# A change to a kernel

A Trainium2 kernel in Tile. Each change is traced through the code before it is run; then its result is given, and at the end why.

## The inputs

From the reference program:

~~~python
D_MODEL = 1024
BATCH = 1
SEQ = 1024
DEPTH = 1
MIX_WIDTH = D_MODEL
POOL_WIDTH = D_MODEL // 4
POOL_WINDOWS = (2, 4, 8, 16)
POOL_GROUP = POOL_WIDTH // len(POOL_WINDOWS)
HEAD_DIM = 64
ATTN_WIDTH = MIX_WIDTH - POOL_WIDTH
N_HEADS = ATTN_WIDTH // HEAD_DIM
DILATED_CONFIGS = ((128, 1), (512, 4), (2048, 16))
BLOCK = 128
ROPE_THETA = 10000.0
IN_WIDTH = POOL_WIDTH + 3 * ATTN_WIDTH
_FF_RAW = -(-8 * D_MODEL // 3)
D_FF = ((_FF_RAW + 255) // 256) * 256
EPS = 1e-6
kernel_name = "hybrid_pool_dilated_attn_block"
_drawn_inputs = setup_inputs
def setup_inputs(seed: int = 0) -> dict:
    key = jax.random.key(seed)
    ks = jax.random.split(key, 13)
    f32 = jnp.float32
    nrm = lambda k, shape, s: jax.random.normal(k, shape, f32) * s
    return {
        "x": jax.random.normal(ks[0], (BATCH, SEQ, D_MODEL), f32),
        "ln_pre_mix": 1.0 + nrm(ks[1], (DEPTH, D_MODEL), 0.05),
        "w_in": nrm(ks[2], (DEPTH, D_MODEL, IN_WIDTH), D_MODEL ** -0.5),
        "w_pool": nrm(ks[3], (DEPTH, len(POOL_WINDOWS), POOL_GROUP, POOL_GROUP), POOL_GROUP ** -0.5),
        "pool_scale": 1.0 + nrm(ks[4], (DEPTH, POOL_WIDTH), 0.1),
        "w_out": nrm(ks[5], (DEPTH, MIX_WIDTH, D_MODEL), MIX_WIDTH ** -0.5),
        "ln_post_mix": 1.0 + nrm(ks[6], (DEPTH, D_MODEL), 0.05),
        "ln_pre_ffn": 1.0 + nrm(ks[7], (DEPTH, D_MODEL), 0.05),
        "w_gate": nrm(ks[8], (DEPTH, D_MODEL, D_FF), D_MODEL ** -0.5),
        "w_up": nrm(ks[9], (DEPTH, D_MODEL, D_FF), D_MODEL ** -0.5),
        "w_down": nrm(ks[10], (DEPTH, D_FF, D_MODEL), D_FF ** -0.5),
        "ln_post_ffn": 1.0 + nrm(ks[11], (DEPTH, D_MODEL), 0.05),
    }
def setup_inputs(seed=0):
    import zlib
    import numpy as np
    out = dict(_drawn_inputs(seed))
    spreads = {}
    factors = {}
    for name, (base, spread) in spreads.items():
        noise = np.random.default_rng([zlib.crc32(name.encode()), seed]).standard_normal(out[name].shape)
        drawn = base * np.exp(spread * noise) if base else spread * noise
        out[name] = __import__('jax').numpy.asarray(drawn.astype(out[name].dtype))
    for name, factor in factors.items():
        out[name] = (out[name] * factor).astype(out[name].dtype)
    return out
~~~

## The kernel

This version passes the check below.

~~~python
from contextlib import ExitStack
import numpy as np
import concourse.bass as bass
import concourse.tile as tile
from concourse import mybir
from concourse._compat import with_exitstack
F32 = mybir.dt.float32
F32R = mybir.dt.float32r
AF = mybir.ActivationFunctionType
ALU = mybir.AluOpType
PSUM = bass.MemoryType.PSUM
DRAM = bass.MemoryType.DRAM
P = 128
T = 1024
D = 1024
NK = 8
NPAIR = 6
NF = 22
EPS = 1e-6
PPB = 8
PTB = 2
FWB = 5
S_END = 0.5
M_AT = 0.65
W_AT = 0.7
ON_DVE = ((0, 1),)
SWAP16 = [(i + 16) % 32 for i in range(32)]
def view(ap, offset, dims):
    return bass.AP(tensor=ap.tensor, offset=ap.offset + offset, ap=[list(ap.ap[0])] + [list(d) for d in dims])
@with_exitstack
def hybrid_block(ctx: ExitStack, tc: tile.TileContext, xT, w_in, w_pool, w_out, w_gate, w_up, w_down,
                 g1, g2, g3, g4, pscale, cost, sint, maskA, maskB, quadA, quadB, lsel, ident, perm, pinv, pinv0, out):
    nc = tc.nc
    mm = nc.tensor.matmul
    const = ctx.enter_context(tc.tile_pool(name="const", bufs=1))
    wpool = ctx.enter_context(tc.tile_pool(name="wpool", bufs=1))
    small = ctx.enter_context(tc.tile_pool(name="small", bufs=3))
    dram = ctx.enter_context(tc.tile_pool(name="dram", bufs=1, space=DRAM))
    psum = ctx.enter_context(tc.tile_pool(name="psum", bufs=2, space=PSUM))
    def bank(tag):
        return psum.tile([P, 512], F32, name="ps_" + tag, tag=tag)
    mixd = dram.tile([NK, P, T], F32, name="mixd")
    x1d = dram.tile([NK, P, T], F32, name="x1d")
    def cload(src, shape, name, pool=None):
        t = (pool or const).tile(shape, F32, name=name)
        nc.sync.dma_start(t, src)
        return t
    def raw_tile(src):
        r = wpool.tile([P, 1024], F32, name="wraw", tag="wraw", bufs=2)
        nc.sync.dma_start(r if len(src.ap) == 2 else r.rearrange("p (k m) -> p k m", k=NK), src)
        return r
    def split(dst, src, eng):
        nc.scalar.activation(dst[:, 0], src, AF.Copy)
        eng.tensor_tensor(dst[:, 1], src, dst[:, 0].bitcast(F32), ALU.subtract)
    def wtile(src, eng=None, pool=None, tag="whl", bufs=2):
        r = raw_tile(src)
        w = (pool or wpool).tile([P, 2, 1024], F32R, name=tag, tag=tag, bufs=bufs)
        split(w, r, eng or nc.gpsimd)
        return w
    PASSES = ((0, 0), (0, 1), (1, 0))
    half = const.tile([P, 1], F32, name="half")
    nc.vector.memset(half, -0.5)
    def rsqrt_mean(ssq, n, name):
        v = small.tile([P, n], F32, name=name + "v")
        nc.vector.tensor_scalar(v, ssq, 1.0 / D, EPS, op0=ALU.mult, op1=ALU.add)
        r = small.tile([P, n], F32, name=name + "r")
        nc.gpsimd.tensor_tensor(r, v, half.to_broadcast([P, n]), ALU.pow)
        return r
    xgp = ctx.enter_context(tc.tile_pool(name="xg", bufs=1, side="right"))
    right, left = ExitStack(), ExitStack()
    con1 = left.enter_context(tc.tile_pool(name="con1", bufs=1))
    att = left.enter_context(tc.tile_pool(name="att", bufs=2))
    qkp = right.enter_context(tc.tile_pool(name="qkp", bufs=1, side="right"))
    def slot(k, shape, dt, name):
        return xgp.tile(shape, dt, name=name, tag="xk%d" % k)
    g1s = cload(g1, [P, NK], "g1s", con1)
    g2s, g3s, g4s = (cload(g, [P, NK], "g%ds" % (n + 2)) for n, g in enumerate((g2, g3, g4)))
    idt = cload(ident, [P, P], "idt")
    ones = const.tile([P, 1], F32, name="ones")
    nc.vector.memset(ones, 1.0)
    xk = [slot(k, [P, 2, T], F32R, "x%d" % k) for k in range(NK)]
    sq = qkp.tile([P, T], F32, name="sq", tag="vT", bufs=1)
    w0 = []
    acc0 = {}
    for i, tag in enumerate(("s", "t")):
        for h in range(2):
            acc0[i, h] = bank(tag)
    def first(i, k):
        for a, b in PASSES:
            for h in range(2):
                mm(acc0[i, h], w0[i][:, a, k * P:(k + 1) * P], xk[k][:, b, h * 512:(h + 1) * 512],
                   start=(k == 0 and a + b == 0), stop=(k == NK - 1 and a == 1))
    def load_x(k):
        r = att.tile([P, T], F32, name="xraw", tag="pp", bufs=PPB)
        nc.sync.dma_start(r, xT[:, k])
        nc.scalar.activation(xk[k][:, 0], r, AF.Copy, scale=g1s[:, k:k + 1])
        nc.vector.scalar_tensor_tensor(xk[k][:, 1], r, g1s[:, k:k + 1], xk[k][:, 0].bitcast(F32),
                                       op0=ALU.mult, op1=ALU.subtract)
        return r
    def square(k, r):
        if k == 0:
            nc.scalar.activation(sq, r, AF.Square)
        else:
            nc.scalar.activation(r, r, AF.Square)
            nc.vector.tensor_tensor(sq, sq, r, ALU.add)
    xr0 = []
    for k in range(NK):
        xr0.append(load_x(k))
        if k < 2:
            w0.append(wtile(w_in[k], nc.gpsimd))
            for kk in range(k + 1):
                first(k, kk)
        if k < NK - 1:
            for i in range(min(k, 2)):
                first(i, k)
            square(k, xr0[k])
    square(NK - 1, xr0[NK - 1])
    cosr = cload(cost, [P, T], "cosr", con1)
    sinr = cload(sint, [P, T], "sinr", con1)
    mA = cload(maskA, [P, 256], "mA", con1)
    mB = cload(maskB, [P, 256], "mB", con1)
    qd = [cload(quadA, [P, 4], "qdA", con1), cload(quadB, [P, 4], "qdB", con1)]
    ls = [cload(lsel[i], [P, P], "ls%d" % i, con1) for i in range(2)]
    pmt = cload(perm, [P, P], "pmt", con1)
    sp = bank("o")
    for c in range(NK):
        mm(sp[:, c:c + 1], sq[:, c * P:(c + 1) * P], ones, start=True, stop=True)
        o = 512 * (c // 4)
        mm(sp[:, NK + c:NK + c + 1], sq[:, o + c % 4:o + 512:4], ones, start=True, stop=True)
    rstd = rsqrt_mean(sp[:, :2 * NK], 2 * NK, "n1")
    for i in range(2):
        first(i, NK - 1)
    def rstd_rows(rb):
        for h in range(2):
            pb = bank("o")
            for c in range(4):
                nc.tensor.transpose(pb[:, c * P:(c + 1) * P], rstd[:, 4 * h + c:4 * h + c + 1].to_broadcast([P, P]),
                                    idt)
            nc.scalar.activation(rb[:, h * 512:(h + 1) * 512], pb, AF.Copy)
    rb = att.tile([P, T], F32, name="rb", tag="pp", bufs=PPB)
    rstd_rows(rb)
    for h in range(2):
        sl = slice(h * 512, (h + 1) * 512)
        nc.vector.tensor_tensor(cosr[:, sl], cosr[:, sl], rb[:, sl], ALU.mult)
        nc.vector.tensor_tensor(sinr[:, sl], sinr[:, sl], rb[:, sl], ALU.mult)
    NAT = [[P, 4], [1, 32]]
    def rope(ps, h, dst, cls, eng=nc.gpsimd):
        sl = slice(h * 512, (h + 1) * 512)
        s = qkp.tile([P, 512], F32, name="rsw", tag="rsw", bufs=1)
        nc.vector.stream_shuffle(s, ps, SWAP16)
        c = qkp.tile([P, 512], F32, name="rco", tag="rco", bufs=1)
        nc.vector.tensor_tensor(c, ps, cosr[:, sl], ALU.mult)
        eng.tensor_tensor(s, s, sinr[:, sl], ALU.mult)
        eng.tensor_tensor(c, c, s, ALU.add)
        if cls:
            src = c.rearrange("p (j r) -> p r j", r=4)
            d = dst.rearrange("p a (r j) -> p a r j", r=4)[:, :, :, h * P:(h + 1) * P]
            for a in range(2):
                own, oth = slice(64 * a, 64 * a + 64), slice(64 - 64 * a, 128 - 64 * a)
                nc.scalar.activation(d[own, a], src[own], AF.Copy)
                nc.vector.tensor_tensor(d[oth, a], src[own], d[own, a].bitcast(F32), ALU.subtract)
        else:
            hi, lo = dst
            for a in range(2):
                own, oth = slice(64 * a, 64 * a + 64), slice(64 - 64 * a, 128 - 64 * a)
                nc.scalar.activation(hi[own, a], c[own], AF.Copy)
                nc.vector.tensor_copy(hi[oth, a], c[own])
                nc.vector.tensor_tensor(lo[own], c[own], hi[own, a].bitcast(F32), ALU.subtract)
    class Pair:
        pass
    def proj_half(mt, h, state, done):
        box = {}
        def step(k):
            if k == 0:
                if h == 0:
                    state["w%d" % mt] = wtile(w_in[mt], None, *((qkp, "k") if mt == 2 else ()))
                box["ps"] = bank("pj")
            w = state["w%d" % mt]
            for a, b in PASSES:
                mm(box["ps"], w[:, a, k * P:(k + 1) * P], xk[k][:, b, h * 512:(h + 1) * 512],
                   start=(k == 0 and a + b == 0), stop=(k == NK - 1 and a == 1))
            if k == NK - 1:
                done(box["ps"])
        return [lambda k=k: step(k) for k in range(NK)]
    def new_q(pr, h):
        pr.q[h] = (qkp.tile([P, 2, 512], F32R, name="qh", tag="qh", bufs=3),
                   qkp.tile([P, 512], F32R, name="ql", tag="ql", bufs=3))
        return pr.q[h]
    def q_half(pr, h):
        return proj_half(3 * pr.p, h, pr.st, lambda ps: rope(ps, h, new_q(pr, h), False))
    def k_half(pr, h):
        def done(ps):
            if h == 0:
                pr.k = qkp.tile([P, 2, T], F32R, name="k", tag="k", bufs=2)
            rope(ps, h, pr.k, True)
        return proj_half(3 * pr.p + 1, h, pr.st, done)
    def v_done(pr, h, ps):
        if h == 0:
            pr.vT = qkp.tile([P, T], F32, name="vT", tag="vT", bufs=1)
        sl = slice(h * 512, (h + 1) * 512)
        nc.scalar.activation(pr.vT[:, sl], ps, AF.Copy)
    def v_half(pr, h):
        return proj_half(3 * pr.p + 2, h, pr.st, lambda ps: v_done(pr, h, ps))
    def v_turn(pr):
        pr.v = {}
        def step(nat, h):
            if h == 0:
                pr.v[nat] = att.tile([P, 2, NK, P], F32R, name="v%d" % nat, tag="v%d" % nat, bufs=1)
            dst = pr.v[nat]
            t = bank("t")
            for j in range(4):
                src = (pr.vT[:, h * 512 + j:(h + 1) * 512:4] if nat
                       else pr.vT[:, h * 512 + j * P:h * 512 + (j + 1) * P])
                nc.tensor.transpose(t[:, j * P:(j + 1) * P], src, idt)
            for j in range(4):
                sc = rstd[:, NK * nat + 4 * h + j:NK * nat + 4 * h + j + 1]
                tj = t[:, j * P:(j + 1) * P]
                hi = dst[:, 0, 4 * h + j]
                nc.scalar.activation(hi, tj, AF.Copy, scale=sc)
                nc.vector.scalar_tensor_tensor(dst[:, 1, 4 * h + j], tj, sc, hi.bitcast(F32),
                                               op0=ALU.mult, op1=ALU.subtract)
        return [lambda n=n, h=h: step(n, h) for n, h in ((1, 0), (0, 0), (1, 1), (0, 1))]
    def narrow(side, h, j):
        return h == 0 and (side == 1 or j == 0)
    def scores(pr, h):
        un = pr.un[h] = Pair()
        un.sx = small.tile([P, 2, 2, 4, 2, 2], F32, name="sx", tag="sx")
        un.pp = {}
        def step(hd, side, jj):
            rows = slice(hd * 64, hd * 64 + 64)
            if jj == 0:
                un.pp[hd, side] = att.tile([P, 4, 256], F32, name="pp", tag="pp", bufs=PPB)
            pt = un.pp[hd, side]
            sx = un.sx
            q, kc = pr.q[h], pr.k
            s = bank("s")
            for j in (2 * jj, 2 * jj + 1):
                so = s[:, (j % 2) * 256:(j % 2) * 256 + 256]
                qb = 4 * h + j
                lo = 128 if narrow(side, h, j) else 0
                qs = slice(j * P, (j + 1) * P) if side == 0 else slice(j, 512, 4)
                for n, (lhs, kk) in enumerate(((q[0][:, hd, qs], kc[:, hd]), (q[1][rows, qs], kc[rows, hd]))):
                    rhs = (view(kk, 32 * max(qb - 1, 0), [[256, 4], [1, 64]]) if side == 0
                           else kk[:, j * 256:(j + 1) * 256])
                    mm(so, lhs, rhs, start=(n == 0), stop=(n == 1))
            for j in (2 * jj, 2 * jj + 1):
                so = s[:, (j % 2) * 256:(j % 2) * 256 + 256]
                lo = 128 if narrow(side, h, j) else 0
                if side == 0:
                    nb = 1 if lo else 2
                    so4 = so.rearrange("p (r b i) -> p r b i", r=4, b=2)[:, :, :nb]
                    mk4 = mA.rearrange("p (r b i) -> p r b i", r=4, b=2)[:, :, 2 - nb:]
                    po4 = pt[:, j, lo:].rearrange("p (b i r) -> p r b i", r=4, b=nb)
                    if lo:
                        so4, mk4, po4 = so4[:, :, 0], mk4[:, :, 0], po4[:, :, 0]
                else:
                    so4, mk4, po4 = so[:, :256 - lo], mB[:, lo:], pt[:, j, lo:]
                nc.vector.tensor_tensor_reduce(
                    po4, so4, mk4, op0=ALU.add, op1=ALU.min, scale=-0.125,
                    scalar=3e38, accum_out=sx[:, 0, side, j, hd, 0:1])
                nc.scalar.activation(pt[:, j, lo:], pt[:, j, lo:], AF.Exp,
                                     bias=sx[:, 0, side, j, hd, 0:1], scale=-1.0,
                                     accum_out=sx[:, 0, side, j, hd, 1:2])
        return [lambda a=a: step(*a) for a in [(hd, sd, jj) for hd in range(2) for sd in (1, 0) for jj in range(2)]]
    def merge(pr, h):
        un = pr.un[h]
        sx = un.sx
        ex = small.tile([P, 2, 4, 4, 4], F32, name="ex", tag="ex", bufs=2)
        own = sx[:, 0].rearrange("p s j a b -> p s j (a b)")
        e = bank("o")
        for sd in range(2):
            nc.vector.tensor_tensor(ex[:, sd], own[:, 1 - sd][:, None].to_broadcast([P, 4, 4, 4]),
                                    qd[1 - sd][:, :, None, None].to_broadcast([P, 4, 4, 4]), ALU.mult)
            mm(e[:, sd * 64:sd * 64 + 64], ls[sd], ex[:, sd].rearrange("p a b c -> p (a b c)"), start=True, stop=True)
        ev = e[:, :128].rearrange("p (s a b c) -> p s a c b", s=2, a=4, b=4)
        em = small.tile([P, 2, 4, 4, 4], F32, name="em", tag="em", bufs=2)
        for sd in range(2):
            nc.vector.tensor_tensor(em[:, sd], ev[:, sd], qd[sd][:, None, None, :].to_broadcast([P, 4, 4, 4]), ALU.mult)
        nc.vector.tensor_reduce(sx[:, 1].rearrange("p s j a b -> p (s j a b)"),
                                em.rearrange("p s a c b -> p (s a c) b"), op=ALU.add, axis=mybir.AxisListType.X)
        sv = sx.rearrange("p o s j a b -> p o (s j a) b")
        nm = small.tile([P, 16], F32, name="nm", tag="nm")
        nc.vector.tensor_tensor(nm, sv[:, 0, :, 0], sv[:, 1, :, 0], ALU.min)
        dd = small.tile([P, 2, 16], F32, name="dd", tag="dd")
        nc.vector.tensor_tensor(dd, nm[:, None].to_broadcast([P, 2, 16]), sv[:, :, :, 0], ALU.subtract)
        nc.scalar.activation(dd, dd, AF.Exp)
        de = small.tile([P, 2, 16], F32, name="de", tag="de")
        nc.vector.tensor_tensor(de, dd, sv[:, :, :, 1], ALU.mult)
        nc.vector.tensor_tensor(nm, de[:, 0], de[:, 1], ALU.add)
        nc.vector.reciprocal(nm, nm)
        wv = small.tile([P, 2, 4, 2], F32, name="wv", tag="wv")
        nc.vector.tensor_tensor(wv.rearrange("p s j a -> p (s j a)"), nm, dd[:, 0], ALU.mult)
        un.wv = wv
    def weigh(pr, h):
        un = pr.un[h]
        def step(hd, side, j):
            lo = 128 if narrow(side, h, j) else 0
            pv = un.pp[hd, side][:, j, lo:]
            if (hd, side) in ON_DVE:
                nc.vector.tensor_scalar(pv, pv, un.wv[:, side, j, hd:hd + 1], None, op0=ALU.mult)
            else:
                nc.gpsimd.tensor_scalar(pv, pv, un.wv[:, side, j, hd:hd + 1], 1.0, op0=ALU.mult, op1=ALU.mult)
        return [lambda a=(hd, side, j): step(*a) for hd in range(2) for side in (1, 0) for j in range(4)]
    GROUPS = ([[(1, r, r, 1) for r in range(4)],
               [(0, 0, 0, 1), (0, 0, 1, 0), (0, 1, 1, 1), (0, 1, 2, 0)],
               [(0, 2, 2, 1), (0, 2, 3, 0), (0, 3, 3, 1)]],
              [[(1, r, r, 0) for r in range(4)],
               [(1, 4 + r, r, 1) for r in range(4)],
               [(0, 4, 0, 1), (0, 4, 1, 0), (0, 5, 1, 1), (0, 5, 2, 0)],
               [(0, 6, 2, 1), (0, 6, 3, 0), (0, 7, 3, 1), (0, 3, 0, 0)]])
    def values(pr, h):
        un = pr.un[h]
        groups = GROUPS[h]
        turned, o = {}, {}
        def turn(hd, gi):
            g = groups[gi]
            t = bank("t")
            for n, (side, kb, qs, part) in enumerate(g):
                nc.tensor.transpose(t[:, n * P:(n + 1) * P], un.pp[hd, side][:, qs, part * P:part * P + P],
                                    idt if side else pmt)
            w = len(g) * P
            ptr = turned[hd, gi] = att.tile([P, 2, 512], F32R, name="ptr", tag="ptr", bufs=PTB)
            nc.scalar.activation(ptr[:, 0, :w], t[:, :w], AF.Copy)
            nc.vector.tensor_tensor(ptr[:, 1, :w], t[:, :w], ptr[:, 0, :w].bitcast(F32), ALU.subtract)
        def product(hd, gi):
            g = groups[gi]
            if gi == 0:
                o[hd] = bank("o")
                if hd == 0:
                    un.mix = att.tile([P, 512], F32, name="mix", tag="mix")
            ptr = turned[hd, gi]
            n = 0
            while n < len(g):
                side, kb, qs, part = g[n]
                two = side == 0 and n + 1 < len(g) and g[n + 1][1] == kb
                wd = 2 * P if two else P
                if side == 1:
                    oo = o[hd][0:64, qs * P:(qs + 1) * P]
                else:
                    oo = view(o[hd][0:64], 32 * qs, ([[32, 2]] if two else []) + NAT)
                last = gi == len(groups) - 1 and n + wd // P == len(g)
                for i, (a, b) in enumerate(PASSES):
                    mm(oo, pr.v[side][:, a, kb, hd * 64:hd * 64 + 64], ptr[:, b, n * P:n * P + wd],
                       start=(gi == 0 and n == 0 and i == 0), stop=(last and i == 2), skip_group_check=True)
                n += wd // P
            if gi == len(groups) - 1:
                mix = un.mix[64 * hd:64 * hd + 64].rearrange("p (j r) -> p r j", r=4)
                res = o[hd][0:64].rearrange("p (r j) -> p r j", r=4)
                if hd == 0:
                    nc.scalar.activation(mix, res, AF.Copy)
                else:
                    nc.vector.tensor_copy(mix, res)
                    nc.sync.dma_start(mixd[2 + pr.p, :, h * 512:(h + 1) * 512], un.mix)
        ids = [(hd, gi) for hd in range(2) for gi in range(len(groups))]
        return [lambda a=a: turn(*a) for a in ids], [lambda a=a: product(*a) for a in ids]
    pool = Pair()
    pool.st = {}
    def pool_half(i, h):
        def done(ps):
            if i + h == 0:
                pool.u = qkp.tile([P, 2, T], F32, name="u", tag="k", bufs=2)
            nc.scalar.activation(pool.u[:, i, h * 512:(h + 1) * 512], ps, AF.Copy)
        return proj_half(18 + i, h, pool.st, done)
    def pool_means():
        rb, s20 = (lambda t: (t[:, 0], t[:, 1]))(slot(0, [P, 2, T], F32, "rbs"))
        rstd_rows(rb)
        b = [slot(1 + i, [P, 2, T], F32, "pb%d" % i) for i in range(2)]
        s21 = slot(3, [P, 2, T], F32, "s21")[:, 0]
        for i in range(2):
            pool_mean(i, pool.u[:, i], rb, b[i][:, 0], b[i][:, 1], (s20, s21)[i], nc.vector if i else nc.gpsimd)
    def pool_mean(i, u, rb, b0, b1, s2, eng):
        def shift(o, a, s):
            eng.tensor_tensor(o[:, s:], a[:, s:], a[:, :T - s], ALU.add)
            eng.tensor_copy(o[:, :s], a[:, :s])
        nc.vector.tensor_tensor(u, u, rb, ALU.mult)
        shift(b0, u, 1)
        shift(b1, b0, 2)
        if i == 1:
            shift(b0, b1, 4)
            shift(b1, b0, 8)
        for (lo, hi), b in (((0, 64), b0), ((64, 128), b1)):
            t0 = small.tile([P, 16], F32, name="pt0", tag="pt0")
            nc.vector.tensor_tensor(t0[lo:hi], b[lo:hi, :16], pi0[lo:hi, i], ALU.mult)
            nc.vector.tensor_tensor(s2[lo:hi, :16], t0[lo:hi], u[lo:hi, :16], ALU.subtract)
            nc.vector.scalar_tensor_tensor(s2[lo:hi, 16:], b[lo:hi, 16:], pi[lo:hi, i:i + 1], u[lo:hi, 16:],
                                           op0=ALU.mult, op1=ALU.subtract)
        dhl = slot(1 + i, [P, 2, T], F32R, "dhl")
        split(dhl, s2, eng)
        wr = att.tile([P, P], F32, name="wpr", tag="mix")
        nc.sync.dma_start(wr, w_pool[i])
        wp = att.tile([P, 2, P], F32R, name="wp", tag="mix")
        split(wp, wr, nc.vector)
        for h in range(2):
            ps = bank("pj")
            for n, (a, b) in enumerate(PASSES):
                mm(ps, wp[:, a], dhl[:, b, h * 512:(h + 1) * 512], start=(n == 0), stop=(n == 2))
            mix = att.tile([P, 512], F32, name="mixp", tag="mix")
            nc.scalar.activation(mix, ps, AF.Copy, scale=psc[:, i:i + 1])
            nc.sync.dma_start(mixd[i, :, h * 512:(h + 1) * 512], mix)
    psc = cload(pscale, [P, 2], "psc", con1)
    pi = cload(pinv, [P, 2], "pi", con1)
    pi0 = cload(pinv0, [P, 2, 16], "pi0", con1)
    def emit(*lists):
        todo = []
        for n, (steps, lo, hi) in enumerate(lists):
            for i, s in enumerate(steps):
                todo.append((lo + (hi - lo) * i / max(len(steps), 1), n, i, s))
        todo.sort(key=lambda x: x[:3])
        for x in todo:
            x[3]()
    pairs = []
    for p in range(NPAIR):
        pr = Pair()
        pr.p, pr.q, pr.un, pr.st = p, {}, {}, {}
        pairs.append(pr)
    q0 = [new_q(pairs[0], h) for h in range(2)]
    rope(acc0[0, 0], 0, q0[0], False)
    pairs[0].k = qkp.tile([P, 2, T], F32R, name="k", tag="k", bufs=2)
    rope(acc0[1, 0], 0, pairs[0].k, True, nc.vector)
    rope(acc0[1, 1], 1, pairs[0].k, True)
    rope(acc0[0, 1], 1, q0[1], False)
    def fill(p, slot):
        nx = pairs[p + 1] if p + 1 < NPAIR else None
        if slot == 0:
            f = v_half(pairs[p], 0) + v_half(pairs[p], 1) if p == 0 else v_half(pairs[p], 1)
            if nx:
                return f + q_half(nx, 0) + q_half(nx, 1)
            return f + [s for i in range(2) for h in range(2) for s in pool_half(i, h)]
        if nx and p == 0:
            return k_half(nx, 0) + k_half(nx, 1) + v_half(nx, 0)
        if nx:
            return k_half(nx, 0) + k_half(nx, 1) + v_half(nx, 0)
        return [pool_means]
    prev = None
    for p in range(NPAIR):
        pr = pairs[p]
        for h in range(2):
            lists = []
            if h == 1:
                for f in v_turn(pr):
                    f()
            lists.append((scores(pr, h), 0.0, S_END))
            if prev:
                ts, vs = values(*prev)
                n = len(ts)
                lists += [(ts, 0.0, 1.0 - 1.5 / n), (vs, 1.5 / n, 1.0)]
                lists.append((weigh(*prev)[8:], -0.1, 0.4))
            lists.append((fill(p, h), 0.02, 1.0))
            lists.append(([lambda h=h: merge(pr, h)], M_AT, M_AT))
            lists.append(([lambda h=h: [f() for f in weigh(pr, h)[:8]]], W_AT, W_AT))
            emit(*lists)
            prev = (pr, h)
    KS = ((2, 3), (4, 5), (0, 1), (6, 7))
    def mixed(h, new):
        m = {}
        for n, ks in enumerate(KS):
            r = wpool.tile([P, 2, 512], F32, name="wraw", tag="wraw", bufs=2)
            t = new(n)
            for i, k in enumerate(ks):
                m[k] = t[:, i]
            for sl in ((slice(0, 1), slice(1, 2)) if n == 3 else (slice(0, 2),)):
                nc.sync.dma_start(r[:, sl], mixd[ks[0] + sl.start:ks[0] + sl.stop, :, h * 512:(h + 1) * 512]
                                  .rearrange("k p t -> p k t"))
                nc.scalar.activation(t[:, sl, 0], r[:, sl], AF.Copy)
                nc.vector.tensor_tensor(t[:, sl, 1], r[:, sl], t[:, sl, 0].bitcast(F32), ALU.subtract)
        return m
    def out_proj(h, m, z, done):
        box = {}
        def step(d, ks):
            if ks[0] == KS[0][0]:
                box["w"] = wtile(w_out[d])
                box["ps"] = bank("s" if d % 2 else "pj")
            w = box["w"]
            for k in ks:
                for a, b in PASSES:
                    mm(box["ps"], w[:, a, k * P:(k + 1) * P], m[k][:, b],
                       start=(k == KS[0][0] and a + b == 0), stop=(k == KS[3][1] and a == 1))
            if ks[0] == KS[3][0]:
                nc.scalar.activation(z(d), box["ps"], AF.Copy)
                if done:
                    done(d, box["ps"])
        return [lambda a=(d, ks): step(*a) for d in range(NK) for ks in KS]
    def zrows(h):
        zs = [slot(2 * h + i, [P, 4, 512], F32, "z%d%d" % (h, i)) for i in range(2)]
        return lambda d: zs[d // 4][:, d % 4]
    m0 = mixed(0, lambda n: slot(4 + n, [P, 2, 2, 512], F32R, "m0%d" % n))
    z0 = zrows(0)
    ts, vs = values(*prev)
    n = len(ts)
    emit((weigh(*prev)[8:], -0.1, 0.4), (ts, 0.0, 1.0 - 1.5 / n), (vs, 1.5 / n, 1.0),
         (out_proj(0, m0, z0, None), 0.1, 1.0))
    right.close()
    left.close()
    mid = ctx.enter_context(tc.tile_pool(name="mid", bufs=1, side="right"))
    ffnl = ctx.enter_context(tc.tile_pool(name="ffnl", bufs=1))
    h2 = (ffnl.tile([P, NK, T], F32R, name="h2h"), ffnl.tile([P, NK, T], F32R, name="h2l"))
    def strip(name, bufs):
        return ffnl.tile([P, 512], F32, name=name, tag=name, bufs=bufs)
    class Squares:
        def __init__(self):
            self.sq = strip("sq", 1)
        def add(self, d, src):
            if d == 0:
                nc.scalar.activation(self.sq, src, AF.Square)
            else:
                jk = strip("p", 3)
                nc.scalar.activation(jk, src, AF.Square)
                nc.vector.tensor_tensor(self.sq, self.sq, jk, ALU.add)
        def rows(self):
            sp = bank("o")
            for c in range(4):
                mm(sp[:, c:c + 1], self.sq[:, c * P:(c + 1) * P], ones, start=True, stop=True)
            r = rsqrt_mean(sp[:, :4], 4, "nr")
            pb = bank("o")
            for c in range(4):
                nc.tensor.transpose(pb[:, c * P:(c + 1) * P], r[:, c:c + 1].to_broadcast([P, P]), idt)
            rb = strip("rb", 1)
            nc.scalar.activation(rb, pb, AF.Copy)
            return rb
    def residual(h, z, sq):
        sl = slice(h * 512, (h + 1) * 512)
        rb = sq.rows()
        s3 = Squares()
        for d in range(NK):
            if d % 2 == 0:
                xr = wpool.tile([P, 2, 512], F32, name="wraw", tag="wraw", bufs=2)
                nc.sync.dma_start(xr, xT[:, d:d + 2, sl])
            zd = z(d)
            nc.vector.scalar_tensor_tensor(zd, zd, g2s[:, d:d + 1], rb, op0=ALU.mult, op1=ALU.mult)
            nc.gpsimd.tensor_tensor(zd, zd, xr[:, d % 2], ALU.add)
            nc.sync.dma_start(x1d[d, :, sl], zd)
            s3.add(d, zd)
        rb = s3.rows()
        for d in range(NK):
            p = strip("p", 3)
            nc.vector.scalar_tensor_tensor(p, z(d), g3s[:, d:d + 1], rb, op0=ALU.mult, op1=ALU.mult)
            nc.scalar.activation(h2[0][:, d, sl], p, AF.Copy)
            (nc.gpsimd if d % 2 else nc.vector).tensor_tensor(h2[1][:, d, sl], p, h2[0][:, d, sl].bitcast(F32),
                                                              ALU.subtract)
    sq0 = Squares()
    for d in range(NK):
        sq0.add(d, z0(d))
    residual(0, z0, sq0)
    m1 = mixed(1, lambda n: mid.tile([P, 2, 2, 512], F32R, name="fw", tag="fw", bufs=FWB))
    z1 = zrows(1)
    sq1 = Squares()
    emit((out_proj(1, m1, z1, sq1.add), 0.0, 1.0))
    residual(1, z1, sq1)
    ys = [slot(k, [P, 2, T], F32, "y%d" % k) for k in range(4)]
    y = [ys[d // 2][:, d % 2] for d in range(NK)]
    ffs = {}
    def ftile(src):
        return wtile(src, None, mid, "fw", FWB)
    def gate_up(f, hs=(0, 1)):
        wg = ftile(w_gate[f])
        wu = ftile(w_up[f])
        if f not in ffs:
            ffs[f] = slot(4 + f % 4, [P, 2, T], F32R, "ff%d" % f)
        ff = ffs[f]
        for h in hs:
            pg, pu = bank("pj"), bank("s")
            for ps, w in ((pg, wg), (pu, wu)):
                for k in range(NK):
                    for a, b in PASSES:
                        mm(ps, w[:, a, k * P:(k + 1) * P], h2[b][:, k, h * 512:(h + 1) * 512],
                           start=(k == 0 and a + b == 0), stop=(k == NK - 1 and a == 1))
            sg = strip("p", 3)
            nc.scalar.activation(sg, pg, AF.Silu)
            nc.vector.tensor_tensor(sg, sg, pu, ALU.mult)
            sl = slice(h * 512, (h + 1) * 512)
            nc.scalar.activation(ff[:, 0, sl], sg, AF.Copy)
            nc.vector.tensor_tensor(ff[:, 1, sl], sg, ff[:, 0, sl].bitcast(F32), ALU.subtract)
    def down(g, last):
        ws = [wtile(w_down[2 * g + i]) for i in range(2)]
        fs = [ffs[2 * g + i] for i in range(2)]
        for h in range(2):
            sl = slice(h * 512, (h + 1) * 512)
            if last:
                sq = Squares()
            for d in range(NK):
                ps = bank("o" if d % 2 else "t")
                n = 0
                for i in range(2):
                    for a, b in PASSES:
                        mm(ps, ws[i][:, a, d * P:(d + 1) * P], fs[i][:, b, sl], start=(n == 0), stop=(n == 5))
                        n += 1
                if g == 0:
                    nc.scalar.activation(y[d][:, sl], ps, AF.Copy)
                else:
                    nc.vector.tensor_tensor(y[d][:, sl], y[d][:, sl], ps, ALU.add)
                if last:
                    sq.add(d, y[d][:, sl])
            if last:
                finish(h, sq)
    def finish(h, sq):
        sl = slice(h * 512, (h + 1) * 512)
        xs = []
        for n in range(2):
            xs.append(mid.tile([P, 4, 512], F32, name="fw", tag="fw", bufs=FWB))
            nc.sync.dma_start(xs[n], x1d[4 * n:4 * n + 4, :, sl].rearrange("k p t -> p k t"))
        rb = sq.rows()
        for d in range(NK):
            yd = y[d][:, sl]
            nc.vector.scalar_tensor_tensor(yd, yd, g4s[:, d:d + 1], rb, op0=ALU.mult, op1=ALU.mult)
            (nc.vector if h and d % 3 == 0 else nc.gpsimd).tensor_tensor(yd, yd, xs[d // 4][:, d % 4], ALU.add)
            nc.sync.dma_start(out[d * P:(d + 1) * P, sl], yd)
    EARLY = 3
    for h in range(2):
        for f in range(EARLY):
            gate_up(f, (h,))
    down(0, False)
    for f in range(EARLY, NF):
        gate_up(f)
        if f % 2 == 0:
            down(f // 2 - 1, False)
    down(NF // 2 - 1, True)
def _rope_rows():
    d = np.concatenate([np.arange(0, 16), np.arange(32, 48), np.arange(16, 32), np.arange(48, 64)])
    return d
def _consts():
    freqs = (10000.0 ** (-np.arange(32) * (2.0 / 64))).astype(np.float32)
    ang = (np.arange(T, dtype=np.float32)[None, :] * freqs[:, None]).astype(np.float32)
    cos = np.cos(ang.astype(np.float64))
    sin = np.sin(ang.astype(np.float64))
    d = np.tile(_rope_rows(), 2)
    f = d % 32
    cost = cos[f].astype(np.float32)
    sint = (np.where(d < 32, -1.0, 1.0)[:, None] * sin[f]).astype(np.float32)
    p = np.arange(128)
    nat = p
    dist = np.concatenate([128 + nat[:, None] - nat[None, :], nat[:, None] - nat[None, :]], axis=1)
    neg = -3e38
    dist = dist.reshape(128, 2, 32, 4).transpose(0, 3, 1, 2).reshape(128, 256)
    maskA = np.where((dist >= 0) & (dist <= 128), 0.0, neg).astype(np.float32)
    ds = np.concatenate([128 + p[:, None] - p[None, :], p[:, None] - p[None, :]], axis=1)
    cnt = np.where(ds >= 0, (ds <= 128).astype(int) + (ds % 4 == 0), 0)
    maskB = np.where(cnt == 0, neg, np.where(cnt == 2, 8.0 * np.log(2.0), 0.0)).astype(np.float32)
    four = np.arange(4)[None, :]
    quadA = (p[:, None] % 4 == four).astype(np.float32)
    quadB = (p[:, None] // 32 == four).astype(np.float32)
    toA = (p[:, None] % 32 == p[None, :] // 4).astype(np.float32)
    lsel = np.stack([toA, toA.T])
    ident = np.eye(128, dtype=np.float32)
    perm = (32 * (p[:, None] % 4) + p[:, None] // 4 == p[None, :]).astype(np.float32)
    win = np.array([[2, 4], [8, 16]])
    wp = np.stack([win[i][p // 64] for i in range(2)], axis=1)
    pinv = (1.0 / wp).astype(np.float32)
    pinv0 = (1.0 / np.minimum(np.arange(16)[None, None] + 1, wp[:, :, None])).astype(np.float32)
    return dict(cost=cost, sint=sint, maskA=maskA, maskB=maskB, quadA=quadA, quadB=quadB, lsel=lsel, ident=ident,
                perm=perm, pinv=pinv, pinv0=pinv0)
def _arrange(i):
    x = np.asarray(i["x"])[0]
    w_in = np.asarray(i["w_in"])[0]
    a = {}
    a["xT"] = x.T.reshape(NK, P, T).transpose(1, 0, 2)
    rr = _rope_rows()
    cols = []
    for p in range(NPAIR):
        qk = np.concatenate([p * 128 + rr, p * 128 + 64 + rr])
        cols += [256 + qk, 1024 + qk, 1792 + p * 128 + np.arange(128)]
    cols += [np.arange(128), np.arange(128, 256)]
    wi = w_in[:, np.concatenate(cols)]
    def mtiles(w):
        return w.reshape(NK, P, -1, P).transpose(2, 1, 0, 3)
    a["w_in"] = mtiles(wi)
    wp = np.asarray(i["w_pool"])[0]
    bd = np.zeros((2, P, P), wp.dtype)
    for g in range(4):
        o = 64 * (g % 2)
        bd[g // 2, o:o + 64, o:o + 64] = wp[g]
    a["w_pool"] = bd
    a["w_out"] = mtiles(np.asarray(i["w_out"])[0])
    a["w_gate"] = mtiles(np.asarray(i["w_gate"])[0])
    a["w_up"] = mtiles(np.asarray(i["w_up"])[0])
    a["w_down"] = np.asarray(i["w_down"])[0].reshape(NF, P, D)
    a["g1"] = np.asarray(i["ln_pre_mix"])[0].reshape(NK, P).T
    a["g2"] = np.asarray(i["ln_post_mix"])[0].reshape(NK, P).T
    a["g3"] = np.asarray(i["ln_pre_ffn"])[0].reshape(NK, P).T
    a["g4"] = np.asarray(i["ln_post_ffn"])[0].reshape(NK, P).T
    a["pscale"] = np.asarray(i["pool_scale"])[0].reshape(2, P).T
    a.update(_consts())
    return a
_ARGS = ["xT", "w_in", "w_pool", "w_out", "w_gate", "w_up", "w_down", "g1", "g2", "g3", "g4", "pscale",
         "cost", "sint", "maskA", "maskB", "quadA", "quadB", "lsel", "ident",
         "perm", "pinv", "pinv0"]
def kernel(**inputs):
    import concourse.bacc as _bacc
    from concourse.bass_utils import run_bass_kernel_spmd as _run
    nc = _bacc.Bacc("TRN2", target_bir_lowering=False, num_devices=1)
    arrs = _arrange(inputs)
    arrays, args = {}, []
    for name in _ARGS:
        a = np.ascontiguousarray(arrs[name])
        arrays["in_%s_dram" % name] = a
        args.append(nc.dram_tensor("in_%s_dram" % name, a.shape, mybir.dt.from_np(a.dtype), kind="ExternalInput").ap())
    o = nc.dram_tensor("out_0_dram", (D, T), F32, kind="ExternalOutput").ap()
    with tile.TileContext(nc, schedule_with_timeline_sim=True) as tc:
        hybrid_block(tc, *args, o)
    r = _run(nc, [arrays], core_ids=[0])
    return np.ascontiguousarray(np.asarray(r.results[0]["out_0_dram"]).T).reshape(1, T, D)
~~~

## The check

Each version is built for the chip and then run in the instruction-level simulator with its race detector on. The run must end, and the outputs must be finite and agree with the reference within bounds. A version can fail by a data race, a semaphore race, a deadlock, NaN or inf, wrong values, a read of memory that it has not written, or a refusal by the build. The simulator fills memory that was never written with NaN and refuses most reads of bytes that still belong to an earlier tile. Tile gives a tile its slot at its first write; tiles of one tag take their slots in the order in which the code first writes them, while other ready work may be reordered; a deadlock over slots is found when the kernel is built. The race detector takes semaphore waits and drains, with what follows from them, as order. Queue order serves between TensorE's matmuls and transposes, except in the row-tile case below; on another engine it does not order a compute instruction's write after an earlier compute instruction's read, whatever the distance. It also counts as data races, when nothing orders them, two engines on one PSUM bank and 32-partition quadrant, reads included; two matmuls from different row tiles of one tiling mode into one bank and quadrant; and two Pool instructions in which different Q7 cores both read or both write the same 16 partitions, the cores being counted from each operand's start partition. A wait on an engine's compute instruction covers its earlier compute instructions. Most reads of SBUF or PSUM bytes last written under another tensor's name are refused, padding included.

## Change 1, to the kernel above

~~~diff
--- before.py
+++ after.py
@@ -20,6 +20,7 @@
 PPB = 8
 PTB = 2
 FWB = 5
+EARLY = 3
 S_END = 0.5
 M_AT = 0.65
 W_AT = 0.7
@@ -519,57 +520,65 @@
             return rb
     def residual(h, z, sq):
         sl = slice(h * 512, (h + 1) * 512)
-        rb = sq.rows()
         s3 = Squares()
-        for d in range(NK):
-            if d % 2 == 0:
-                xr = wpool.tile([P, 2, 512], F32, name="wraw", tag="wraw", bufs=2)
-                nc.sync.dma_start(xr, xT[:, d:d + 2, sl])
-            zd = z(d)
-            nc.vector.scalar_tensor_tensor(zd, zd, g2s[:, d:d + 1], rb, op0=ALU.mult, op1=ALU.mult)
-            nc.gpsimd.tensor_tensor(zd, zd, xr[:, d % 2], ALU.add)
-            nc.sync.dma_start(x1d[d, :, sl], zd)
-            s3.add(d, zd)
-        rb = s3.rows()
-        for d in range(NK):
+        box = {}
+        def first_rows():
+            box["r"] = sq.rows()
+        def add(i):
+            xr = wpool.tile([P, 2, 512], F32, name="wraw", tag="wraw", bufs=2)
+            nc.sync.dma_start(xr, xT[:, 2 * i:2 * i + 2, sl])
+            for d in (2 * i, 2 * i + 1):
+                zd = z(d)
+                nc.vector.scalar_tensor_tensor(zd, zd, g2s[:, d:d + 1], box["r"], op0=ALU.mult, op1=ALU.mult)
+                nc.gpsimd.tensor_tensor(zd, zd, xr[:, d % 2], ALU.add)
+                nc.sync.dma_start(x1d[d, :, sl], zd)
+                s3.add(d, zd)
+        def second_rows():
+            box["r"] = s3.rows()
+        def scale(d):
             p = strip("p", 3)
-            nc.vector.scalar_tensor_tensor(p, z(d), g3s[:, d:d + 1], rb, op0=ALU.mult, op1=ALU.mult)
+            nc.vector.scalar_tensor_tensor(p, z(d), g3s[:, d:d + 1], box["r"], op0=ALU.mult, op1=ALU.mult)
             nc.scalar.activation(h2[0][:, d, sl], p, AF.Copy)
             (nc.gpsimd if d % 2 else nc.vector).tensor_tensor(h2[1][:, d, sl], p, h2[0][:, d, sl].bitcast(F32),
                                                               ALU.subtract)
+        return ([first_rows] + [lambda i=i: add(i) for i in range(4)],
+                [second_rows] + [lambda d=d: scale(d) for d in range(NK)])
+    m1 = mixed(1, lambda n: mid.tile([P, 2, 2, 512], F32R, name="fw", tag="fw", bufs=FWB))
     sq0 = Squares()
-    for d in range(NK):
-        sq0.add(d, z0(d))
-    residual(0, z0, sq0)
-    m1 = mixed(1, lambda n: mid.tile([P, 2, 2, 512], F32R, name="fw", tag="fw", bufs=FWB))
     z1 = zrows(1)
     sq1 = Squares()
-    emit((out_proj(1, m1, z1, sq1.add), 0.0, 1.0))
-    residual(1, z1, sq1)
+    ra, rs = residual(0, z0, sq0)
+    emit((out_proj(1, m1, z1, sq1.add), 0.0, 1.0), ([lambda d=d: sq0.add(d, z0(d)) for d in range(NK)], 0.0, 0.1),
+         (ra, 0.15, 0.4), (rs, 0.5, 0.9))
+    ra1, rs1 = residual(1, z1, sq1)
     ys = [slot(k, [P, 2, T], F32, "y%d" % k) for k in range(4)]
     y = [ys[d // 2][:, d % 2] for d in range(NK)]
     ffs = {}
     def ftile(src):
         return wtile(src, None, mid, "fw", FWB)
     def gate_up(f, hs=(0, 1)):
-        wg = ftile(w_gate[f])
-        wu = ftile(w_up[f])
-        if f not in ffs:
-            ffs[f] = slot(4 + f % 4, [P, 2, T], F32R, "ff%d" % f)
-        ff = ffs[f]
-        for h in hs:
-            pg, pu = bank("pj"), bank("s")
-            for ps, w in ((pg, wg), (pu, wu)):
-                for k in range(NK):
-                    for a, b in PASSES:
-                        mm(ps, w[:, a, k * P:(k + 1) * P], h2[b][:, k, h * 512:(h + 1) * 512],
-                           start=(k == 0 and a + b == 0), stop=(k == NK - 1 and a == 1))
+        box = {}
+        def products(h, i):
+            if h == hs[0] and i == 0:
+                box["w"] = ftile(w_gate[f]), ftile(w_up[f])
+                if f not in ffs:
+                    ffs[f] = slot(4 + f % 4, [P, 2, T], F32R, "ff%d" % f)
+            ps = box[h, i] = bank("s" if i else "pj")
+            w = box["w"][i]
+            for k in range(NK):
+                for a, b in PASSES:
+                    mm(ps, w[:, a, k * P:(k + 1) * P], h2[b][:, k, h * 512:(h + 1) * 512],
+                       start=(k == 0 and a + b == 0), stop=(k == NK - 1 and a == 1))
+            if i == 0:
+                return
+            ff = ffs[f]
             sg = strip("p", 3)
-            nc.scalar.activation(sg, pg, AF.Silu)
-            nc.vector.tensor_tensor(sg, sg, pu, ALU.mult)
+            nc.scalar.activation(sg, box[h, 0], AF.Silu)
+            nc.vector.tensor_tensor(sg, sg, ps, ALU.mult)
             sl = slice(h * 512, (h + 1) * 512)
             nc.scalar.activation(ff[:, 0, sl], sg, AF.Copy)
             nc.vector.tensor_tensor(ff[:, 1, sl], sg, ff[:, 0, sl].bitcast(F32), ALU.subtract)
+        return [lambda a=(h, i): products(*a) for h in hs for i in range(2)]
     def down(g, last):
         ws = [wtile(w_down[2 * g + i]) for i in range(2)]
         fs = [ffs[2 * g + i] for i in range(2)]
@@ -604,13 +613,12 @@
             nc.vector.scalar_tensor_tensor(yd, yd, g4s[:, d:d + 1], rb, op0=ALU.mult, op1=ALU.mult)
             (nc.vector if h and d % 3 == 0 else nc.gpsimd).tensor_tensor(yd, yd, xs[d // 4][:, d % 4], ALU.add)
             nc.sync.dma_start(out[d * P:(d + 1) * P, sl], yd)
-    EARLY = 3
-    for h in range(2):
-        for f in range(EARLY):
-            gate_up(f, (h,))
+    emit(([x for f in range(EARLY) for x in gate_up(f, (0,))], 0.0, 1.0), (ra1, 0.05, 0.4), (rs1, 0.5, 0.9))
+    for f in range(EARLY):
+        emit((gate_up(f, (1,)), 0, 1))
     down(0, False)
     for f in range(EARLY, NF):
-        gate_up(f)
+        emit((gate_up(f), 0, 1))
         if f % 2 == 0:
             down(f // 2 - 1, False)
     down(NF // 2 - 1, True)
~~~

### Trace

1. The diff, hunk by hunk.
 - `EARLY = 3` moves to module level; same value.
 - `residual` becomes a maker of two step lists (`first_rows` and four `add(i)`; `second_rows` and eight `scale(d)`). It touches tags "sq" (bufs 1), "p" (3), "rb" (1), "wraw" (2), "nrv"/"nrr" (3) and PSUM tag "o" (2).
 - `m1 = mixed(1, ...)` moves above `sq0`; tags "wraw" and "fw" (5).
 - The `sq0` squares, `out_proj(1, ...)` and the residual of half 0 are interleaved by one `emit`; the residual of half 1 (`ra1`, `rs1`) moves to a later `emit`.
 - `gate_up` returns steps; tags "wraw", "fw", "pj", "s", "p" and slots xk4 to xk7.
 - The tail runs `gate_up(f, (0,))` for f = 0..2 beside `ra1`, `rs1`; then half 1, then the old loop through `emit`.

2. `EARLY`: nothing reads it before the tail of `hybrid_block`, and the module global serves there. Closed.

3. `m1` earlier: four "fw" tiles of [P, 2, 2, 512] against five buffers. The writers are the ScalarE and VectorE lines of `mixed`, and the reader is `out_proj(1)`. The source `mixd[..., 512:1024]` is written in `values` and `pool_mean`, both traced before. "wraw" turns over through ScalarE and VectorE reads that need only the fw tile. Closed.

4. `gate_up`: for `gate_up(f, (0,))` the first step is (0, 0), so `h == hs[0] and i == 0` fills `box["w"]` and `ffs[f]` before any use. Step (0, 1) reads `box[h, 0]`, set one step earlier. For `(1,)` the first step is (1, 0), and `ffs[f]` already exists. For `(0, 1)` the weights load once, at (0, 0). Closures bind `a=(h, i)`. `h2` of half 0 is written by `scale` in the earlier emit; `rs1` writes only columns 512 to 1023. No unwritten read.

5. Positions in the first new emit. `out_proj` has 32 steps over 0..1, so step i is at i/32; `done(d, ...)`, that is `sq1.add(d, ...)`, runs at step 4d+3: d=0 at 0.094, d=1 at 0.219, d=2 at 0.344, d=3 at 0.469, d=7 at 0.969. `sq0.add(d)` is at 0.0125·d, the last at 0.0875. `ra` has 5 steps over 0.15..0.4: `first_rows` 0.15, `add(0)` 0.20, `add(1)` 0.25, `add(2)` 0.30, `add(3)` 0.35. `rs` starts with `second_rows` at 0.5; its last `scale` is at about 0.856.

6. Does `box["r"]` hold the right rows at each read? `first_rows` at 0.15 precedes the adds, `second_rows` at 0.5 precedes the scales, and `box` belongs to one `residual` call. In the code's order z0 is squared before `add` overwrites it: 0.0875 against 0.20, so the tracked write-after-read edge follows. Closed.

7. `self.sq = strip("sq", 1)` gives a single slot. Its first writer is `nc.scalar.activation(self.sq, src, AF.Square)` at d = 0. The order of first writes in the code is sq0 (0.0), sq1 (0.094), s3 of half 0 (0.20, inside `add(0)`), s3 of half 1 (next emit). Can sq1 take the slot? sq0's last readers are the four matmuls in `sq0.rows()` at 0.15. They need only sq0's eight adds and an "o" bank, and nothing of sq1. Other ready work may go ahead of the blocked ScalarE write, so sq0 frees its slot and sq1 takes it. That handover alone is not a deadlock.

8. Can s3 of half 0 take the slot after sq1? sq1's last readers are the matmuls of `sq1.rows()`, which is `first_rows` of `residual(1, z1, sq1)`, first in `ra1`, emitted in the following emit. So the first write of s3 waits for: all of out_proj(1), sq1.add(0..7), then `sq1.rows()`. The question is whether any of those needs something that comes after s3 in code order.

9. Tag "o", two buffers. `rows` writes `sp = bank("o")` with `mm(sp[:, c:c + 1], self.sq[...], ones, ...)` and then `pb`. Code order of first writes: sq0.rows (sp, pb) at 0.15; s3.rows (sp, pb) in `second_rows` at 0.5; sq1.rows (sp, pb) in the next emit at 0.05. Tiles of one tag are first written in code order, so sp of sq1.rows comes after sp of s3.rows. The latter's first matmul reads s3, which has not been written, because s3's slot waits for sq1.rows. The chain is:
 - s3 first write needs sq1 released;
 - sq1 released needs the matmuls into sq1.rows' sp;
 - that sp follows s3.rows' sp in tag "o";
 - s3.rows' sp first write needs s3 written.
 This closes a cycle with no timing in it.

10. Tag "p", three buffers, asked separately. For d > 0 `add` does `jk = strip("p", 3)`, a ScalarE write of jk, then `nc.vector.tensor_tensor(self.sq, self.sq, jk, ALU.add)`. jk cannot be released until the running sum takes it. Code order: s3 d1 (0.20), sq1 d1 (0.219), s3 d2 and d3 (0.25), s3 d4 and d5 (0.30), s3 d6 and d7 (0.35, after sq1 d2 at 0.344). s3's jk for d1 takes a slot and stays, since s3's sum at d0 has no slot. sq1 d1 passes through. s3 d2 and d3 take the two others and stay. All three are held; s3 d4 cannot be placed, and sq1 d2 comes after it. sq1 therefore never passes d = 1, never reaches d = 7, and never frees "sq". This is a second cycle, reached even before `sq1.rows()`.

11. Could a tile be released earlier than assumed? s3's jk is read by the VectorE add into s3, and that add needs the d0 write. sq1 is read and rewritten by every later add and then by `rows`. No printed line drops either sooner. In the former order each `Squares` object was consumed by its own `rows` before the next one's first write (sq0, s3, sq1, s3), so one buffer sufficed; interleaving overlaps sq1 and s3.

12. Remaining places. "wraw": `xr` in `add(i)` is read by the GpSimd add, which needs sq0's rows only, so it frees. "rb": `rb` of sq0.rows is read by eight VectorE operations not touching s3, and frees. The PSUM banks "pj" and "s" of out_proj are read by ScalarE, and also by `sq1.add`, whose blocked jk would stop them too: a consequence, not a separate fault. New operands keep the engines and memories of the old lines; GpSimd touches no PSUM. y slots xk0 to xk3 are first written in `down`, after z is traced.

13. Weighing. No race, unwritten read or operand refusal appears. The single-buffered "sq" tag is wanted by s3 while sq1 is alive, and sq1's completion waits behind s3's users in tags "p" and "o". Both cycles follow from code order and buffer counts, so they hold on every schedule. A deadlock over slots is expected, found when the kernel is built.

Verdict before the run: it deadlocks (chance of passing: 3 in 100).

### Result

The version deadlocked.

~~~text
DeadlockException: Deadlock detected!
Tile sq_5213 (needed by I-5313, InstActivation from kernel.py::505) is waiting for a slot of tag 'sq' (without tag= or offset=, a tile's tag is its name) of pool 'ffnl' (bufs=1); all of that tag's slots are held by sq_5212.
Tile p_5367 (needed by I-5368, InstActivation from kernel.py::508) is waiting for a slot of tag 'p' (without tag= or offset=, a tile's tag is its name) of pool 'ffnl' (bufs=3); all of that tag's slots are held by p_5317, p_5347, p_5353.
Tile ps_pj_5549 (needed by I-5550, InstMatmult from kernel.py::477) is waiting for a slot of tag 'pj' of pool 'psum' (bufs=2); all of that tag's slots are held by ps_pj_5335, ps_pj_5445.
Tile ps_s_5595 (needed by I-5596, InstMatmult from kernel.py::477) is waiting for a slot of tag 's' of pool 'psum' (bufs=2); all of that tag's slots are held by ps_s_5411, ps_s_5503.
Tile wraw_5723 (needed by I-5724, InstDMACopy from kernel.py::529) is waiting for a slot of tag 'wraw' (without tag= or offset=, a tile's tag is its name) of pool 'wpool' (bufs=2); all of that tag's slots are held by wraw_5634, wraw_5681.
Tile fw_5636 (needed by I-5637, InstActivation from kernel.py::54) is waiting for a slot of tag 'fw' (without tag= or offset=, a tile's tag is its name) of pool 'mid' (bufs=5); all of that tag's slots are held by fw_5187, fw_5192, fw_5197, fw_5202, fw_5631.
If the tiles on a line above must be live at the same time, raise bufs= for their tag or give some of them another tag.
  line 705, in kernel: with tile.TileContext(nc, schedule_with_timeline_sim=True) as tc:
~~~

## Trying a fix

Steps 8 to 10 found it: `sq_5213`, the sum of half 0's `s3`, waits for `sq_5212`, which is `sq1`, while `p_5317`, `p_5347` and `p_5353` fill "p". `sq1` needs separate storage; slot 7, idle until `ffs[3]`, supplies it without another strip.

~~~diff
--- before.py
+++ after.py
@@ -500,5 +500,5 @@
     class Squares:
         def __init__(self):
-            self.sq = strip("sq", 1)
+            self.sq = totals.pop() if totals else strip("sq", 1)
         def add(self, d, src):
             if d == 0:
@@ -545,6 +545,8 @@
                 [second_rows] + [lambda d=d: scale(d) for d in range(NK)])
     m1 = mixed(1, lambda n: mid.tile([P, 2, 2, 512], F32R, name="fw", tag="fw", bufs=FWB))
+    totals = []
     sq0 = Squares()
     z1 = zrows(1)
+    totals.append(slot(7, [P, 512], F32, "sq1"))
     sq1 = Squares()
     ra, rs = residual(0, z0, sq0)
~~~

In code order, sq0 ends at 0.15 before s3 starts at 0.20, and xk7 passes from m0 to sq1 to ff3 after each last use. Every "p", "o", "rb", "wraw" and "fw" tile likewise frees before its successor needs the slot. A second "sq" strip would need 2048 bytes where a count leaves about 600; reusing xk7 adds no space. The remaining risk is an unforeseen schedule or race fault, which appears small. Chance of passing: 91 in 100.

The patched version passed the check.

The pass confirms that taking `sq1` out of "sq" ends the deadlock. The patch cures the fault and keeps the interleaving; it gives up only slot 7's idle time between `m0` and `ffs[3]`. `slot(6, ...)` would likely serve too, since `ffs[2]` comes after `sq1.rows()`. Whose tiles the message names, and the about 600 bytes left, are counts that no run tested. The patched version was not run on a chip.

## Why change 1 failed

The rule is the check's text: a tile gets its slot at its first write, and a tag's first writes follow code order. So each tile's predecessor in a slot has to be released by work that needs nothing behind the waiting write. Before the change, with the same single "sq" slot, each sum ended in its own `rows` before the next one's first write.

On a chip. The build stops while the instructions are being ordered, so no program exists and nothing reaches a chip.

The trace in hindsight. The verdict was right. Steps 8 and 10 decided it, and the positions 0.094, 0.20, 0.30 and 0.344 recount correctly. Step 12 is false for half 1: the GpSimd add "needs sq0's rows only" holds for `ra`, while in `ra1` it needs sq1's rows, and the message lists `wraw_5723` waiting. Step 9's cycle through tag "o" follows from the printed order but is not in the message, so no run shows it alone; the patched version removes it too, since s3 no longer waits for sq1. The message shows all three "p" slots held, as step 10 has it, but not whose squares hold them.

To carry over. When sequential reductions are interleaved, lay out first write and last read of each accumulator per tag, and check whether anything the holder's completion needs waits in turn for the waiter: a scratch slot that the waiter's own instructions hold, or a tile whose first write must follow, in its tag, one that needs the waiter.
